# A change to a kernel

A Trainium2 kernel in raw Bass. Each change is traced through the code before it is run; then its result is given, and at the end why.

## The inputs

From the reference program:

~~~python
D_MODEL = 1024
BATCH = 1
SEQ = 256
DEPTH = 2
HEAD_DIM = 64
A_HEADS = 8
B_HEADS = 4
C_HEADS = 4
A_WIDTH = A_HEADS * HEAD_DIM
B_WIDTH = B_HEADS * HEAD_DIM
C_WIDTH = C_HEADS * HEAD_DIM
MIX_WIDTH = A_WIDTH + B_WIDTH + C_WIDTH
MOBA_BLOCK = 256
MOBA_TOPK = 3
MOBA_QCHUNK = 128
RET_CHUNK = 256
MLSTM_CHUNK = 128
PAD_MULT = 256
CONV_K = 4
RMS_EPS = 1e-6
HEAD_NORM_EPS = 1e-5
ROPE_BASE = 10000.0
SPLIT_SIZES = [A_WIDTH] * 4 + [B_WIDTH] * 4 + [C_WIDTH] * 5 + [C_HEADS, C_HEADS]
N_IN = sum(SPLIT_SIZES)
DEPTH_2 = 1
GRID_W = 64
D_MIX = D_MODEL
N_Q_HEADS = 8
N_KV_HEADS = 2
GQA_GROUP = N_Q_HEADS // N_KV_HEADS
ATTN_W = N_Q_HEADS * HEAD_DIM
KV_W = N_KV_HEADS * HEAD_DIM
LRU_W = D_MIX - ATTN_W
LRU_BLOCKS = 8
LRU_BW = LRU_W // LRU_BLOCKS
LRU_C = 8.0
CONV_W = 4
CONV_PAD_L = 2
ROPE_THETA = 10000.0
ROPE_HALF = HEAD_DIM // 2
Q_BLOCK = 128
N_EXPERTS = 32
TOP_K = 4
D_FF = D_MODEL
SWIGLU_ALPHA = 1.702
SWIGLU_LIMIT = 7.0
MOE_BLOCK = 256
NORM_EPS = 1e-5
def setup_inputs(seed=0):
    out = dict(first_inputs(seed))
    for name, value in second_inputs(seed + 1).items():
        if name != "x":
            out[name + "_2"] = value
    return out
def setup_inputs(seed=0):
    import zlib
    import numpy as np
    out = dict(_drawn_inputs(seed))
    spreads = {}
    factors = {'b_gate_2': 8.0, 'b_up_2': 24.172, 'b_down_2': 8.0}
    for name, (base, spread) in spreads.items():
        noise = np.random.default_rng([zlib.crc32(name.encode()), seed]).standard_normal(out[name].shape)
        drawn = base * np.exp(spread * noise) if base else spread * noise
        out[name] = __import__('jax').numpy.asarray(drawn.astype(out[name].dtype))
    for name, factor in factors.items():
        out[name] = (out[name] * factor).astype(out[name].dtype)
    return out
~~~

## The kernel

This version passes the check below. Parts that the changes do not touch are left out, as marked.

~~~python
from contextlib import ExitStack
import numpy as np
import concourse.bass as bass
from concourse import mybir
F32 = mybir.dt.float32
I32 = mybir.dt.int32
U32 = mybir.dt.uint32
ALU = mybir.AluOpType
ACT = mybir.ActivationFunctionType
AX = mybir.AxisListType.X
P = 128
D = 1024
S = 256
TC = S // P
KC = D // P
HD = 64
DEPTH = 2
A_HEADS, B_HEADS, C_HEADS = 8, 4, 4
LRU = 512
LC = LRU // P
# ... lines 21 to 27 stand in the diff
LRU_C, SWIGLU_ALPHA, SWIGLU_LIMIT = 8.0, 1.702, 7.0
RMS_EPS, HEAD_EPS, NORM_EPS = 1e-6, 1e-5, 1e-5
SCALE = HD ** -0.5
IN_GROUPS = [(4096, 264), (3072, 512), (0, 512), (512, 512), (3584, 512),
             (1024, 512), (1536, 512), (2048, 512), (2560, 512)]
# ... lines 33 to 49 stand in the diff
COL2 = {k: DEPTH * N_ROWS1 + v for k, v in
        {"norm1": 0, "conv_w": 8, "conv_b": 24, "ba": 28, "bi": 36, "lam": 44, "attn_g": 52, "lru_g": 56, "norm2": 60}.items()}
N_ROWS = DEPTH * N_ROWS1 + 68
N_ROW_LOADS, N_PARAM_LOADS = 3, 9 + 6
def shape_constants():
# ... lines 55 to 61 left out
    half = HD // 2
# ... lines 63 to 80 left out
    for name, fn in (("rope_cos", np.cos), ("rope_sin", np.sin)):
        cols = []
        for c in range(TC):
            tok = 128 * c + p
            for pos in (tok // 64, tok % 64):
                a = (pos.astype(f)[:, None] * inv[None, :]).astype(f)
# ... lines 87 to 94 stand in the diff
        at[k] = (pos, v.shape[1])
        pos += v.shape[1]
    return np.concatenate([v.astype(f) for v in t.values()], 1), at
def build(nc, ins, out):
    consts_at = ins["consts_at"]
    ctx = ExitStack()
    with ctx:
        def sb(name, shape, dt=F32):
            return ctx.enter_context(nc.sbuf_tensor(name, shape, dt))
        def sem(name):
            return ctx.enter_context(nc.semaphore(name))
        ring = sb("ring", [P, SLOTS + 2, SLOT])
# ... lines 107 to 112 left out
        def K(name):
            a, n = consts_at[name]
            return const[:, a:a + n]
        ident, ones = K("ident"), K("ones")
        x = sb("x", [P, TC, D])
        xn = sb("xn", [P, TC, D])
# ... lines 119 to 132 left out
        mem1 = sb("mem1", [P, 8 * S])
        mem2 = sb("mem2", [P, 4 * 260])
        mem3 = sb("mem3", [P, 8 * S])
        mem4 = sb("mem4", [P, C_HEADS * CAUSAL])
        mem5 = sb("mem5", [P, 6 * CAUSAL])
        vA = before(1, 2048, (TC, 512))
        vC = sb("vC", [P, TC, C_HEADS, HD + 1])
        cg = sb("cg", [P, TC, 264])
        vgB = before(0, 2048, (TC, 512))
        agT = before(0, 0, (4, S))
        eg = before(0, 1024, (4, S))
# ... lines 144 to 177 left out
        neg2, sum2, half_b = small[:, 80:88], small[:, 88:96], small[:, 192:208]
        def score_banks(pair):
            return PJ[0:2] if pair == 1 else SC
# ... lines 181 to 187 stand in the diff
            a = mem2[:, at[0]:at[0] + n]
            at[0] += n
            return a if len(shape) == 1 else a.rearrange("p (c n) -> p c n", c=shape[0])
        logits, mask, expL, gates, half_gates = (piece(TC, E) for _ in range(5))
# ... lines 192 to 199 stand in the diff
        gatesT = mem4[0:E, D:D + S]
# ... lines 201 to 222 stand in the diff
        xn_ready = sem("xn_ready")
        xw_ready = sem("xw_ready")
        tr_ready, tr_used = sem("tr_ready"), sem("tr_used")
        pj_ready, pj_used = sem("pj_ready"), sem("pj_used")
        sc_ready, sc_used = sem("sc_ready"), sem("sc_used")
        out_ready = sem("out_ready")
        act_arg, act_res = sem("act_arg"), sem("act_res")
        pow_arg, pow_res = sem("pow_arg"), sem("pow_res")
        probs_ready = sem("probs_ready")
        qkC_ready, rotB_ready = sem("qkC_ready"), sem("rotB_ready")
        yC_ready, yB_ready = sem("yC_ready"), sem("yB_ready")
        fills = sem("fills")
        dve_step = sem("dve_step")
        xc_ready, lru_w_in, lru_w_zero = sem("xc_ready"), sem("lru_w_in"), sem("lru_w_zero")
        qk_ready, lru_ready, y2_ready = sem("qk_ready"), sem("lru_ready"), sem("y2_ready")
        bias_in, bdown_in, wr_in = sem("bias_in"), sem("bdown_in"), sem("wr_in")
        mask_ready, gates_ready, count_ready = sem("mask_ready"), sem("gates_ready"), sem("count_ready")
# ... lines 240 to 246 stand in the diff
                self.eng, self.s, self.base, self.n = eng, s, base, 0
            def go(self, i):
                i.then_inc(self.s, 1)
                self.n += 1
            def wait(self):
                self.eng.wait_ge(self.s, self.base + self.n)
            def do(self, i):
                self.go(i)
                self.wait()
# ... lines 256 to 263 left out
        for name, key, pat in (("norm1_g_2", "norm1", "(c p) -> c p"), ("conv_w_2", "conv_w", "t (c p) -> (t c) p"),
# ... lines 265 to 268 left out
            src = ins[name][0].rearrange(pat, p=P)
# ... lines 270 to 277 left out
        slot_base = [DEPTH * n + 1 for n in in_loads]
        @block.sync
        def _(sp):
            sp.dma_start(x[:, 0, :], ins["x"][0, 0:P, :]).then_inc(x_in[0], 16)
            sp.dma_start(const[:, 0:2 * P], ins["consts"][:, 0:2 * P]).then_inc(ident_in, 16)
            def load(slot, dst, src):
                sp.dma_start(dst, src).then_inc(w_in_slot[slot], 16)
# ... lines 285 to 287 left out
            def slot_free(turn, l):
                if turn >= SLOTS:
                    sp.wait_ge(pj_ready, l * PJ_L + (PJ_0 + 2 * (turn - SLOTS + 1)))
                elif turn in (3, 4):
                    sp.wait_ge(out_ready, l * OUT_L + (OUT_0 - 4 + turn))
                else:
                    sp.wait_ge(pj_ready, l * PJ_L + [1, 3, 5, 0, 0, 1][turn])
                sp.sem_inc(load_begun, 1)
            for l in range(DEPTH):
                w_in, w_out = ins["w_in"][l], ins["w_out"][l]
                for turn in range(LAYER_TURNS - 1):
# ... lines 299 to 303 left out
                    if l == 0 and turn == 2:
                        sp.dma_start(const[:, 2 * P:], ins["consts"][:, 2 * P:]).then_inc(consts_in, 16)
                    if l == 0 and turn == 3:
                        for dst, src in param_loads:
                            sp.dma_start(dst, src).then_inc(params_in, 16)
                        sp.dma_start(gb_all[:, :, :], ins["gate_bias"].rearrange("l (g h) -> h l g", g=2),
                                     allow_slow_non_contiguous=True).then_inc(params_in, 16)
            for turn in range(BLOCK2_TURNS):
                slot_free(turn, DEPTH)
                if turn < len(IN2_GROUPS):
                    load_cols(turn, ins["w_in_2"][0], *IN2_GROUPS[turn])
# ... lines 315 to 354 stand in the diff
            sp.wait_ge(out_done, 16 * TC)
        @block.gpsimd
        def _(pool):
            def load(dst, src, s):
                pool.dma_start(dst, src).then_inc(s, 16)
            pool.memset(vC[:, :, :, HD:HD + 1], 1.0).then_inc(fills, 1)
# ... lines 361 to 364 left out
            def power(n, count):
                pool.wait_ge(pow_arg, count)
# ... lines 367 to 388 left out
            pool.wait_ge(xn_ready, DEPTH + 2)
# ... lines 390 to 392 left out
        def _(act):
            A = nc.scalar.activation
            act.dma_start(x[:, 1, :], ins["x"][0, P:2 * P, :]).then_inc(x_in[1], 16)
            for dst, src in row_loads:
                act.dma_start(dst, src).then_inc(rows_in, 16)
# ... lines 398 to 404 left out
            with act.Fori(0, DEPTH) as l:
# ... lines 406 to 408 left out
                def used(i):
                    i.then_inc(pj_used, 1)
# ... lines 411 to 504 left out
            for d in range(2):
                for g in range(2):
                    for h in range(2):
                        b = unit2(6 + 4 * d + 2 * g + h)
                        for j in range(2):
                            c = 2 * h + j
                            i = A(gate[d][g][:, c, :], b[:, S * j:S * (j + 1)], ACT.Tanh, scale=0.5,
                                  bias=half_b[:, 8 * g + 4 * d + c:8 * g + 4 * d + c + 1])
# ... lines 513 to 534 left out
            for dst, src in ((sqL, gate[0][0]), (sqA, ao)):
                arg2()
                A(dst[:, :, :], src[:, :, :], ACT.Square).then_inc(act_res, 1)
            squares(x_ready, 2 * DEPTH + 4, x, xn)
            arg2()
            for c in range(TC):
                i = A(expL[:, c, :], logits[:, c, :], ACT.Exp, bias=negL[:, c:c + 1])
# ... lines 542 to 564 stand in the diff
            i.then_inc(act_res, 1)
        @block.tensor
        def _(pe):
            mm = nc.tensor.matmul
            tp = nc.tensor.transpose
            def arrived(slot, n):
                pe.wait_ge(w_in_slot[slot], n * 16)
# ... lines 572 to 583 left out
            def causal_scores(b, stationary, moving, r):
                mm(b[:, 0:S], stationary[r:r + HD, 0:P], moving[r:r + HD, :], start=True, stop=True)
                return mm(b[:, S:CAUSAL], stationary[r:r + HD, P:S], moving[r:r + HD, P:S], start=True, stop=True,
                          skip_group_check=True)
            pe.sem_inc(pj_ready, PJ_0)
            pe.sem_inc(out_ready, OUT_0)
# ... lines 590 to 592 left out
            tp(TR[1][:, 0:n], rows[0:n, :], ident[0:n, 0:n]).then_inc(tr_ready, 1)
            with pe.Fori(0, DEPTH) as l:
                def pj(u):
                    if u >= 4:
                        pe.wait_ge(pj_used, l * PJ_L + (u - 3))
# ... lines 598 to 605 left out
                def group(g, kind, parts=(0, 1)):
                    slot, n = g % SLOTS, IN_GROUPS[g][1]
# ... lines 608 to 630 left out
                def a_out(pair):
                    b = sc([14, 17, 24, 25][pair])
                    pe.wait_ge(tr_used, l * TR_L + [9, 11, 13, 16][pair])
                    for kc in range(2):
                        for j in range(2):
                            h = 2 * pair + j
                            src = probT[:, j, 0:S] if kc == 0 else probT[:, j, S:CAUSAL]
# ... lines 638 to 684 left out
                for c in range(TC):
                    b = sc(8 + c)
                    for h in range(C_HEADS):
                        o = b[:, (HD + 1) * h:(HD + 1) * (h + 1)]
                        lhs = [wC[:, h, 0:P]] if c == 0 else [wC[:, h, P:S], wC[:, h, S:CAUSAL]]
                        for s, w in enumerate(lhs):
                            i = mm(o, w, vC[:, s, h, :], start=(s == 0), stop=(s == len(lhs) - 1),
                                   skip_group_check=True)
# ... lines 693 to 783 left out
            def group2(g, kind, u, parts=(0, 1)):
                slot, n = g, IN2_GROUPS[g][1]
# ... lines 786 to 830 left out
            def turn2(pair):
                pe.wait_ge(probs_ready, DEPTH * 4 + pair + 1)
                for j in range(2):
                    b = tr2()
                    for kc in range(2):
                        for c in range(TC):
                            i = tp(b[:, S * kc + P * c:S * kc + P * (c + 1)],
                                   p2[:, 2 * (pair % 2) + j, S * c + P * kc:S * c + P * (kc + 1)], ident)
                    i.then_inc(tr_ready, 1)
# ... lines 840 to 849 left out
            def attn_rows(ks, first):
                pe.wait_ge(y2_ready, 1 if first else 2)
# ... lines 852 to 866 left out
            pe.wait_ge(pj_used, DEPTH * PJ_L + 16)
# ... lines 868 to 871 left out
            def lru_rows(n):
# ... lines 873 to 875 left out
                i.then_inc(out_ready, 1)
# ... lines 877 to 879 left out
            attn_rows((1, 3), False).then_inc(out_ready, 1)
            pe.wait_ge(act_res, DEPTH * RES_L + 14)
            b = tr2()
            for s, sq in enumerate((sqA, sqL)):
                for c in range(TC):
                    for k in range(LC):
                        i = mm(b[:, 2 * s + c:2 * s + c + 1], sq[:, k, P * c:P * (c + 1)], ones[:, 0:1], start=(k == 0),
                               stop=(k == LC - 1), skip_group_check=True)
            i.then_inc(tr_ready, 1)
# ... lines 889 to 929 stand in the diff
                for k in range(KC):
                    i = mm(PJ[0][:, E * c:E * (c + 1)], hT[:, k, P * c:P * (c + 1)], wr[:, k, :],
                           start=(k == 0), stop=(k == KC - 1), skip_group_check=True)
            i.then_inc(out_ready, 1)
            for c in range(TC):
                for h in range(2):
                    mm(OUT[2 * c + h][:, :], ident, x[:, c, 512 * h:512 * (h + 1)], start=True, stop=False,
                       skip_group_check=True)
            pe.wait_ge(mask_ready, 1)
            before = K("before")
            counts, totals = PJ[0], PJ[1]
            mm(counts[:, 0:E], before, mask[:, 0, :], start=True, stop=True)
            mm(counts[:, E:2 * E], ones, mask[:, 0, :], start=True, stop=False, skip_group_check=True)
            mm(counts[:, E:2 * E], before, mask[:, 1, :], start=False, stop=True, skip_group_check=True).then_inc(out_ready, 1)
            mm(totals[:, 0:E], ones, mask[:, 0, :], start=True, stop=False, skip_group_check=True)
            mm(totals[:, 0:E], ones, mask[:, 1, :], start=False, stop=True, skip_group_check=True)
            for m in range(2):
                for c in range(TC):
                    i = mm(totals[E * m:E * (m + 1), E:E + 1], mask[:, c, :], ones[:, 0:1], start=(c == 0),
                           stop=(c == TC - 1), skip_group_check=True)
            i.then_inc(out_ready, 1)
            pe.wait_ge(gates_ready, 1)
            b = tr2()
            for c in range(TC):
# ... lines 954 to 960 stand in the diff
                i = mm(b[E * m:E * (m + 1), 0:1], before[0:E, 0:E], blocks_of[0:E, :], start=True, stop=True,
                       skip_group_check=True)
            i.then_inc(tr_ready, 1)
            b = tr2()
            for c in range(TC):
# ... lines 966 to 972 stand in the diff
                for h in range(2):
                    mm(OUT[2 * c + h][:, :], gatesT[:, P * c:P * (c + 1)], bdown[:, 512 * h:512 * (h + 1)],
                       start=False, stop=False, skip_group_check=True)
            pe.wait_ge(tr_used, tr_n[0])
            pe.wait_ge(tables_ready, 1)
# ... lines 978 to 1034 stand in the diff
            def bc(a, n):
                return a.unsqueeze(2).to_broadcast([a.shape[0], a.shape[1], n])
            for c in range(TC):
                v.wait_ge(x_in[c], 16)
                v.sem_inc(x_ready, 1)
# ... lines 1040 to 1042 left out
            with v.Fori(0, DEPTH) as l:
# ... lines 1044 to 1058 left out
                def gated(out, tanh, z):
                    return stt(out=out, in0=tanh, scalar=1.0, in1=z, op0=ALU.add, op1=ALU.mult)
                def head_norm(w, gate, nth, ready):
                    s = small[:, 128:136]
                    flat = yBC.rearrange("p (c h) d -> p c (h d)", c=TC)
# ... lines 1064 to 1078 left out
                ts(small[:, 0:2], small[:, 64:66], 1.0 / D, RMS_EPS, ALU.mult, ALU.add).then_inc(pow_arg, 1)
# ... lines 1080 to 1146 left out
                blocks = wC.rearrange("p h (j n) -> p h j n", j=3)[:, :, 0:3:2, :]
# ... lines 1148 to 1344 left out
            for c in range(TC):
# ... lines 1346 to 1356 left out
                table = lambda name: K(name)[:, HD * c:HD * (c + 1)]
# ... lines 1358 to 1441 left out
            v.wait_ge(pj_used, DEPTH * PJ_L + 16)
# ... lines 1443 to 1462 left out
            v.sem_inc(tr_used, 1)
# ... lines 1464 to 1466 left out
            v.sem_inc(tr_used, 1)
            v.wait_ge(out_ready, OUT_0 + OUT_L * DEPTH + 3)
            for banks, at, last in ((PJ, 32, False), (LB, 34, True)):
                for n in range(4):
                    c, h = n // 2, n % 2
                    if last:
                        v.wait_ge(out_ready, OUT_0 + OUT_L * DEPTH + 2 + n)
                    part = x[:, c, 512 * h:512 * (h + 1)]
                    i = stt(out=part, in0=banks[n][:, :], scalar=small[:, at + c:at + c + 1], in1=part, op0=ALU.mult,
                            op1=ALU.add)
# ... lines 1477 to 1483 stand in the diff
            turned_tokens(None)
            res.n += 2
# ... lines 1486 to 1488 left out
            for c in range(TC):
                i = stt(out=xn[:, c, :], in0=x[:, c, :], scalar=small[:, 32 + c:33 + c], in1=roww[:, :], op0=ALU.mult,
                        op1=ALU.mult)
                i.then_inc(xn_ready, 1) if c else st.go(i)
            v.wait_ge(out_ready, OUT_0 + OUT_L * DEPTH + 6)
# ... lines 1494 to 1504 left out
            st.do(v.tensor_copy(top_atf, top_at[:, :, :]))
            for k in range(TOPK):
# ... lines 1507 to 1515 stand in the diff
            result2()
            v.wait_ge(mask_ready, 1)
            st.do(tt(gates, expL, mask, ALU.mult))
            st.do(v.tensor_reduce(rsum, gates, AX, ALU.add))
            st.do(v.reciprocal(rsum, rsum))
            tt(gates, gates, bc(rsum, E), ALU.mult).then_inc(gates_ready, 1)
            v.wait_ge(gates_ready, 1)
            st.go(ts(half_gates, gates, 0.5, None, ALU.mult))
            v.wait_ge(out_ready, OUT_0 + OUT_L * DEPTH + 7)
# ... lines 1525 to 1527 left out
            st2 = st
            select(place[:, 0, 0:1], place[:, 1, 0:1], ex["sel"])
# ... lines 1530 to 1539 stand in the diff
            first = b[0:2 * E, 0:1]
            st.go(v.tensor_copy(block_0, first))
            st.go(tt(block_1, blocks_of, first, ALU.add))
# ... lines 1543 to 1549 stand in the diff
            tr2_done(ts(placeT, b[0:E, 0:S], slot_0[0:E, :], None, ALU.add))
# ... lines 1551 to 1605 stand in the diff
                        op1=ALU.add))
            v.wait_ge(roww_in, 48)
            for c in range(TC):
                for h in range(2):
# ... lines 1610 to 1612 left out
                    i.then_inc(x_ready, 1) if h else i.then_inc(dve_step, 1)
# ... lines 1614 to 1617 left out
def kernel(**inputs):
# ... lines 1619 to 1622 left out
    tables, where = shape_constants()
# ... lines 1624 to 1632 left out
~~~

## The check

Each version is built for the chip and then run in the instruction-level simulator with its race detector on. The run must end, and the outputs must be finite and agree with the reference within bounds. A version can fail by a data race, a semaphore race, a deadlock, NaN or inf, wrong values, a read of memory that it has not written, or a refusal by the build. The simulator fills memory that was never written with NaN and refuses most reads of bytes that still belong to an earlier tile.

## Change 1, to the kernel above

~~~diff
--- before.py
+++ after.py
@@ -21,7 +21,9 @@
 Q_HEADS, KV_HEADS = 8, 2
 E = 32
 TOPK = 4
-T = 64
+T = 32
+Q = P // T
+QD = D // Q
 SLOTS = 6
 SLOT = 4096
 CAUSAL = 3 * P
@@ -33,17 +35,18 @@
 LAYER_TURNS = 12
 IN2_GROUPS = [(768, 512), (512, 256), (0, 512), (1280, 512)]
 BLOCK2_TURNS = 6
-EXPERT_LOADS = [("w_gate_2", 0), ("w_gate_2", 1), ("w_up_2", 0), ("w_up_2", 1), ("w_down_2", 0), ("w_down_2", 1)]
+EXPERT_LOADS = [(w, q) for w in ("w_gate_2", "w_up_2", "w_down_2") for q in range(Q)]
 EXPERT_TURNS = len(EXPERT_LOADS)
 TR_L, PJ_L, SC_L = 16, 18, 27
 ARG_L, RES_L, POW_L = 8, 11, 3
 OUT_L = 4
 PJ_0, OUT_0 = 5, 2
 STEPS_L = 107
-BLOCK_STEPS = 4
-RING = SLOTS + 2
-RING_EXPERTS = 4
-MAX_BLOCKS = 48
+A_STEPS, B_STEPS = 3, 1
+RING = 18
+RING_EXPERTS = 3
+MAX_BLOCKS = 64
+TABLE = MAX_BLOCKS + S // T
 N_ROWS1 = 28
 COL1 = {"norm": 0, "conv_w": 8, "conv_b": 24}
 ROWS1 = (("norm", 8), ("conv_w", 16), ("conv_b", 4))
@@ -87,8 +90,9 @@
                 v = fn(a).astype(f)
                 cols += [-v, v] if name == "rope_sin" else [v, v]
         t[name] = np.concatenate(cols, 1)
-    t["iota64"] = np.tile(np.arange(T, dtype=f), (P, 2))
-    t["iota32"] = np.tile(np.arange(E, dtype=f), (P, 1))
+    t["slot_iota"] = np.tile(np.arange(T, dtype=f), (P, Q))
+    t["iota64"] = np.tile(np.arange(TABLE, dtype=f), (P, 1))
+    t["filled"] = np.tile(np.concatenate([[-1.0], T * np.arange(1, S // T)]).astype(f), (P, 1))
     t["row_head"] = np.concatenate([np.repeat((p == h).astype(f)[:, None], P, 1) for h in range(C_HEADS)], 1)
     at, pos = {}, 0
     for k, v in t.items():
@@ -181,7 +185,8 @@
         def lam(i):
             return small[:, 136 + 8 * i:144 + 8 * i]
         top_at = sb("top_at", [P, TC, 8], U32)
-        n_blocks, n_first, n_used = (sb(n, [P, E], I32) for n in ("n_blocks", "n_first", "n_used"))
+        n_blocks, n_first = sb("n_blocks", [P, E], I32), sb("n_first", [P, E], I32)
+        n_used_a, n_used_b = sb("n_used_a", [P, E], I32), sb("n_used_b", [P, E], I32)
         at = [0]
         def piece(*shape):
             n = int(np.prod(shape))
@@ -192,8 +197,8 @@
         top, top_atf, place = piece(TC, 8), piece(TC, 8), piece(TC, E)
         negL, rsum = piece(TC), piece(TC)
         nblk, ncum = piece(E), piece(E)
-        slot_at, slot_gate = piece(TC, MAX_BLOCKS), piece(TC, MAX_BLOCKS)
-        of_expert = piece(MAX_BLOCKS)[0:2 * E, :]
+        slot_at, slot_gate = piece(TC, TABLE), piece(TC, TABLE)
+        of_expert = piece(TABLE)[0:2 * E, :]
         blocks_of, block_0, block_1, slot_0, mine = (piece(1)[0:2 * E, :] for _ in range(5))
         totals = piece(E)
         n_total = sb("n_total", [P, 1], I32)
@@ -201,22 +206,30 @@
         placeT = mem4[0:E, D + S:D + 2 * S]
         bdown = mem4[0:E, 0:D]
         bias = const[0:2 * E, free_at:free_at + D]
-        xs_sb, xT, g_sb, tanh_g = (mem1[:, 512 * i:512 * (i + 1)] for i in range(4))
-        u_sb, h_sb, hT_sb, y_sb = (mem3[:, 512 * i:512 * (i + 1)] for i in range(4))
-        gT = mem5[:, 1024:1280]
-        sel = mem5[:, 1536:1664].rearrange("p (c n) -> p c n", c=TC)
-        selg = mem5[:, 1664:1920].rearrange("p (c n) -> p c n", c=TC)
-        bsel = mem5[0:2 * E, 1920:1984]
+        xs_sb, xT, g_sb, tanh_g, u_sb, h_sb, hT_sb, y_sb = (mem1[:, QD * i:QD * (i + 1)] for i in range(8))
+        hT_all = mem3[:, :]
+        flat = lambda a: a[:, :, :].rearrange("p c n -> p (c n)")
+        selg = flat(cg)[:, 0:TC * P].rearrange("p (c n) -> p c n", c=TC)
+        gT = flat(cg)[:, TC * P:TC * P + S]
+        in_use = vC[:, :, :, :].rearrange("p c h d -> p (c h d)")
+        sel = in_use[:, 0:TC * T].rearrange("p (c n) -> p c n", c=TC)
+        bsel = in_use[0:2 * E, TC * T:TC * T + T]
+        over = in_use[:, 128:128 + E * (S // T)].rearrange("p (e b) -> p e b", e=E)
+        over_of = in_use[0:2 * E, 128 + E * (S // T):128 + (E + 1) * (S // T)]
+        ring_half = [ring[:, n // 2, 2048 * (n % 2):2048 * (n % 2 + 1)] for n in range(16)]
+        ring_half += [x[:, :, :].rearrange("p c d -> p (c d)"), mem5[:, 0:2048]]
+        assert len(ring_half) == RING
         bank = [ctx.enter_context(nc.psum_tensor(f"bank{i}", [P, 512], F32)) for i in range(8)]
         PJ, TR, SC = bank[0:4], bank[4:6], bank[6:8]
         LB = [bank[6], bank[7], bank[4], bank[5]]
         OUT = [bank[2], bank[3], bank[6], bank[7]]
-        GXS, UXT, YHT, GTB = bank[0], bank[1], bank[4], bank[5]
+        GB, UB, YHT, XGB = bank[0], bank[1], bank[4], bank[5]
         x_in, consts_in = [sem(f"x_in{c}") for c in range(TC)], sem("consts_in")
         rows_in = sem("rows_in")
         ident_in = sem("ident_in")
         params_in, roww_in = sem("params_in"), sem("roww_in")
         w_in_slot = [sem(f"w_in_slot{i}") for i in range(SLOTS + 2)]
+        half_in = [sem(f"half_in{i}") for i in range(RING)]
         w_used = sem("w_used")
         load_begun = sem("load_begun")
         x_ready = sem("x_ready")
@@ -240,7 +253,7 @@
         tables_ready, first_ready = sem("tables_ready"), sem("first_ready")
         out_done = sem("out_done")
         ex = {n: sem("ex_" + n) for n in
-              ("sel", "xs", "xs_out", "xt", "xt_out", "g", "u", "gc", "eg", "h", "ht", "ht_out", "y", "y_out",
+              ("sel", "xs", "xs_out", "xt", "xt_out", "g", "u", "gc", "eg", "h", "ht", "ht_out", "hs", "y", "y_out",
                "selg", "gt", "gt_out", "bsel", "out")}
         class Steps:
             def __init__(self, eng, s, base=0):
@@ -315,40 +328,41 @@
                 else:
                     load_cols(turn, ins["w_out_2"][0], 512 * (turn - len(IN2_GROUPS)), 512)
             def load_turn(e, n):
-                name, h = EXPERT_LOADS[n % EXPERT_TURNS]
-                src = ins[name][0, e, 512 * h:512 * h + 512, :]
-                load(n % RING, ring[:, n % RING, :], src.rearrange("a (p c) n -> p (a c n)", p=P))
+                name, q = EXPERT_LOADS[n % EXPERT_TURNS]
+                src = ins[name][0, e, QD * q:QD * (q + 1), :]
+                sp.dma_start(ring_half[n % RING], src.rearrange("a (p c) n -> p (a c n)", p=P)).then_inc(half_in[n % RING], 16)
             def free_before_experts(n):
-                if n < 4:
-                    sp.wait_ge(pj_ready, PJ_0 + DEPTH * PJ_L + [2, 4, 6, 16][n])
-                elif n < 6:
-                    sp.wait_ge(out_ready, OUT_0 + OUT_L * DEPTH + n)
-                elif n == 6:
+                if n < 8:
+                    sp.wait_ge(pj_ready, PJ_0 + DEPTH * PJ_L + [2, 4, 6, 16][n // 2])
+                elif n < 12:
+                    sp.wait_ge(out_ready, OUT_0 + OUT_L * DEPTH + n // 2)
+                elif n < 14:
                     sp.wait_ge(x_ready, 2 * DEPTH + 6)
+                elif n < 16:
+                    sp.wait_ge(out_ready, OUT_0 + OUT_L * DEPTH + 6)
                 else:
-                    sp.wait_ge(out_ready, OUT_0 + OUT_L * DEPTH + 6)
+                    sp.wait_ge(xn_ready, DEPTH + 3)
+                    sp.wait_ge(out_ready, OUT_0 + OUT_L * DEPTH + 7)
             for n in range(RING):
                 free_before_experts(n)
                 sp.sem_inc(load_begun, 1)
                 load_turn(slice(n // EXPERT_TURNS, n // EXPERT_TURNS + 1), n)
-            def reload(e, turns):
+            def reload(e, one, turns):
                 for n in range(turns):
-                    if n % EXPERT_TURNS == 0:
-                        at = e + n // EXPERT_TURNS
-                        used = sp.value_load(n_used[0:1, bass.ds(at, 1) if n_is_reg else slice(at, at + 1)], min_val=0,
-                                             max_val=EXPERT_TURNS * MAX_BLOCKS)
-                    sp.wait_ge(w_used, used + (n % EXPERT_TURNS + 1))
+                    at = one(e + n // EXPERT_TURNS)
+                    t = n % EXPERT_TURNS
+                    if t in (0, 2 * Q):
+                        table = n_used_b if t else n_used_a
+                        used = sp.value_load(table[0:1, at], min_val=0, max_val=EXPERT_TURNS * MAX_BLOCKS)
+                    sp.wait_ge(w_used, used + (t + 1))
                     sp.sem_inc(load_begun, 1)
-                    ahead = (n + RING) // EXPERT_TURNS
-                    load_turn(bass.ds(e + ahead, 1) if n_is_reg else slice(e + ahead, e + ahead + 1), RING + n)
+                    load_turn(one(e + (n + RING) // EXPERT_TURNS), n + RING)
             round_turns = RING_EXPERTS * EXPERT_TURNS
             rounds, rest = divmod(E * EXPERT_TURNS - RING, round_turns)
-            sp.wait_ge(count_ready, 4)
+            sp.wait_ge(count_ready, 5)
             with sp.Fori(0, rounds) as turn:
-                n_is_reg = True
-                reload(turn * RING_EXPERTS, round_turns)
-            n_is_reg = False
-            reload(rounds * RING_EXPERTS, rest)
+                reload(turn * RING_EXPERTS, lambda e: bass.ds(e, 1), round_turns)
+            reload(rounds * RING_EXPERTS, lambda e: slice(e, e + 1), rest)
             for c in range(TC):
                 sp.wait_ge(x_ready, 2 * DEPTH + 7 + c)
                 sp.dma_start(out[0, P * c:P * (c + 1), :], xn[:, c, :]).then_inc(out_done, 16)
@@ -542,23 +556,34 @@
             i.then_inc(act_res, 1)
             act.sem_inc(ex["y_out"], 1)
             act.wait_ge(ex["xs"], 1)
-            by_chunk = lambda a: a.rearrange("q (p c) -> q c p", c=4)
-            as_chunks = lambda a: a.rearrange("q (c p) -> q c p", c=4)
-            A(as_chunks(xs_sb), by_chunk(GXS[:, :]), ACT.Copy).then_inc(ex["xs_out"], 1)
-            act.wait_ge(count_ready, 4)
-            blocks = act.value_load(n_total[0:1, 0:1], min_val=E, max_val=MAX_BLOCKS - 1)
-            with act.Fori(0, blocks) as j:
+            by_chunk = lambda a: a.rearrange("q (p c) -> q c p", c=2)
+            as_chunks = lambda a: a.rearrange("q (c p) -> q c p", c=2)
+            A(as_chunks(xs_sb), by_chunk(GB[:, 0:QD]), ACT.Copy).then_inc(ex["xs_out"], 1)
+            act.sem_inc(ex["ht_out"], 1)
+            act.wait_ge(count_ready, 5)
+            def gate_up(b, j):
+                act.wait_ge(ex["xs"], j + 2)
+                A(as_chunks(xs_sb), by_chunk(XGB[:, 0:QD]), ACT.Copy).then_inc(ex["xs_out"], 1)
                 act.wait_ge(ex["gc"], j + 1)
                 A(tanh_g, g_sb, ACT.Tanh, scale=SWIGLU_ALPHA / 2).then_inc(ex["eg"], 1)
-                act.wait_ge(ex["xs"], j + 2)
-                A(as_chunks(xs_sb), by_chunk(GXS[:, :]), ACT.Copy).then_inc(ex["xs_out"], 1)
                 act.wait_ge(ex["ht"], j + 1)
-                A(hT_sb, YHT[:, :], ACT.Copy).then_inc(ex["ht_out"], 1)
+                A(hT_all[:, bass.ds(b * QD, QD)], YHT[:, 0:QD], ACT.Copy).then_inc(ex["ht_out"], 1)
+            def down(b, j):
+                act.wait_ge(ex["ht_out"], j + 2)
                 act.wait_ge(ex["y"], j + 1)
-                A(y_sb, YHT[:, :], ACT.Copy).then_inc(ex["y_out"], 1)
+                A(hT_sb, hT_all[:, bass.ds(b * QD, QD)], ACT.Copy).then_inc(ex["hs"], 1)
+                act.wait_ge(ex["y"], j + 2)
+                A(y_sb, YHT[:, 0:QD], ACT.Copy).then_inc(ex["y_out"], 1)
+            with act.Fori(0, E) as e:
+                first = act.value_load(n_first[0:1, bass.ds(e, 1)], min_val=0, max_val=MAX_BLOCKS - 1)
+                count = act.value_load(n_blocks[0:1, bass.ds(e, 1)], min_val=1, max_val=S // T)
+                with act.Fori(0, count) as b:
+                    gate_up(b, first + b)
+                with act.Fori(0, count) as b:
+                    down(b, first + b)
             unread = ring[:, 0, 0:2 * D].rearrange("p (n d) -> p n d", n=4)
             for c in range(TC):
-                act.wait_ge(ex["out"], c + 1)
+                act.wait_ge(ex["out"], 1)
                 for h in range(2):
                     n = 2 * c + h
                     i = A(unread[:, n, :], OUT[n][:, :], ACT.Square, scale=D ** -0.5, accum_out=small[:, 64 + n:65 + n])
@@ -889,41 +914,44 @@
             pe.wait_ge(tr_used, tr_n[0])
             lru_rows(2)
             lru_rows(3)
-            def halves(f):
-                for n in range(2):
-                    i = f(n, slice(T * n, T * (n + 1)))
-                return i
-            def gather(begun=lambda i: None):
-                for c in range(TC):
-                    for n in range(2):
-                        i = mm(GXS[T * n:T * (n + 1), :], sel[:, c, :], xn[:, c, 512 * n:512 * (n + 1)], start=(c == 0),
+            used = lambda i: i.then_inc(w_used, 1)
+            quarter = [slice(T * q, T * (q + 1)) for q in range(Q)]
+            cols_of = [slice(QD * q, QD * (q + 1)) for q in range(Q)]
+            def gather(dst, begun=lambda i: None):
+                for c in range(TC):
+                    for q in range(Q):
+                        i = mm(dst[quarter[q], 0:QD], sel[:, c, :], xn[:, c, cols_of[q]], start=(c == 0),
                                stop=(c == TC - 1), skip_group_check=True)
-                        if c == 0 and n == 0:
+                        if c == 0 and q == 0:
                             begun(i)
                 return i
-            def turn4(dst, src):
-                for c in range(4):
-                    i = tp(dst[:, P * c:P * (c + 1)], src[:, P * c:P * (c + 1)], ident)
-                return i
-            def product(dst, slot, lhs, h, first, last, begun=lambda i: None):
-                w = ring[:, slot, :].rearrange("p (c n) -> p c n", c=4)
-                for c in range(4):
-                    for n in range(2):
-                        i = mm(dst[T * n:T * (n + 1), :], lhs[:, c, T * h:T * (h + 1)], w[:, c, 512 * n:512 * (n + 1)],
-                               start=(first and c == 0), stop=(last and c == 3), skip_group_check=True)
-                        if c == 0 and n == 0:
-                            begun(i)
+            def turn2(dst, src, begun=lambda i: None):
+                begun(tp(dst[:, 0:P], src[:, 0:P], ident))
+                return tp(dst[:, P:2 * P], src[:, P:2 * P], ident)
+            def product(dst, matrix, weights, lhs, biased):
+                lhs = lhs.rearrange("p (c q) -> p c q", c=2)
+                for h in range(Q):
+                    w = weights(Q * matrix + h).rearrange("p (c n) -> p c n", c=2)
+                    for c in range(2):
+                        for q in range(Q):
+                            i = mm(dst[quarter[q], 0:QD], lhs[:, c, quarter[h]], w[:, c, cols_of[q]],
+                                   start=(not biased and h == 0 and c == 0), stop=(h == Q - 1 and c == 1),
+                                   skip_group_check=True)
+                    if h < Q - 1:
+                        used(i)
                 return i
             def biases():
-                for m, dst in enumerate((GXS, UXT)):
-                    of = slice(E * m, E * (m + 1))
-                    i = halves(lambda n, at: mm(dst[at, :], bsel[of, :], bias[of, 512 * n:512 * (n + 1)],
-                                                start=True, stop=False, skip_group_check=True))
+                for q in range(Q):
+                    for m, dst in enumerate((GB, UB)):
+                        of = slice(E * m, E * (m + 1))
+                        mm(dst[quarter[q], 0:QD], bsel[of, :], bias[of, cols_of[q]], start=True, stop=False,
+                           skip_group_check=True)
+            def add_up():
+                for q, c in ((0, 0), (1, 1), (2, 0), (3, 1), (1, 0), (0, 1), (3, 0), (2, 1)):
+                    half = slice(QD * (q % 2), QD * (q % 2 + 1))
+                    i = mm(OUT[2 * c + q // 2][:, half], gT[quarter[q], P * c:P * (c + 1)], y_sb[quarter[q], :],
+                           start=False, stop=False, skip_group_check=True)
                 return i
-            def add_up(c):
-                return halves(lambda n, at: mm(OUT[2 * c + n][:, :], gT[at, P * c:P * (c + 1)], y_sb[at, :],
-                                               start=False, stop=False, skip_group_check=True))
-            chunked = lambda a: a.rearrange("p (c q) -> p c q", c=4)
             turn_tokens(x_ready, 2 * DEPTH + 6, x)
             pe.wait_ge(wr_in, 16)
             for c in range(TC):
@@ -954,7 +982,7 @@
                 i = tp(b[0:E, P * c:P * (c + 1)], gates[:, c, :], ident)
             i.then_inc(tr_ready, 1)
             pe.wait_ge(ex["sel"], 1)
-            gather().then_inc(ex["xs"], 1)
+            gather(GB).then_inc(ex["xs"], 1)
             pe.wait_ge(first_ready, 1)
             b = tr2()
             for m in range(2):
@@ -966,7 +994,7 @@
                 i = tp(b[0:E, P * c:P * (c + 1)], place[:, c, :], ident)
             i.then_inc(tr_ready, 1)
             pe.wait_ge(ex["xs_out"], 1)
-            turn4(UXT, xs_sb).then_inc(ex["xt"], 1)
+            turn2(UB, xs_sb).then_inc(ex["xt"], 1)
             pe.wait_ge(tr_used, tr_n[0] - 1)
             pe.wait_ge(bdown_in, 16)
             for c in range(TC):
@@ -978,57 +1006,63 @@
             b = tr2()
             for n, src in enumerate((placeT, gatesT)):
                 for c in range(TC):
-                    o = MAX_BLOCKS * (2 * n + c)
-                    i = mm(b[:, o:o + MAX_BLOCKS], src[:, P * c:P * (c + 1)], of_expert[0:E, :], start=True, stop=True,
+                    o = TABLE * (2 * n + c)
+                    i = mm(b[:, o:o + TABLE], src[:, P * c:P * (c + 1)], of_expert[0:E, :], start=True, stop=True,
                            skip_group_check=True)
             i.then_inc(tr_ready, 1)
             pe.wait_ge(tr_used, tr_n[0])
-            pe.wait_ge(count_ready, 4)
+            pe.wait_ge(count_ready, 5)
             pe.wait_ge(bias_in, 32)
-            def expert_block(j, turn, at):
-                def arrived_turn(t):
-                    n = EXPERT_TURNS * at + t
-                    before_experts = slot_base[n % RING] if n % RING < SLOTS else 0
-                    arrived(n % RING, turn * (RING_EXPERTS * EXPERT_TURNS // RING) + (before_experts + n // RING + 1))
-                    return n % RING
-                used = lambda i: i.then_inc(w_used, 1)
+            pe.sem_inc(ex["y"], 1)
+            def gate_up(first, j, weights):
                 pe.wait_ge(ex["xt_out"], j + 1)
                 pe.wait_ge(ex["bsel"], j + 1)
+                pe.wait_ge(ex["h"], j + 1)
                 biases()
-                used(product(GXS, arrived_turn(0), chunked(xT), 0, False, False))
-                product(GXS, arrived_turn(1), chunked(xT), 1, False, True).then_inc(ex["g"], 1)
-                used(product(UXT, arrived_turn(2), chunked(xT), 0, False, False, used))
-                product(UXT, arrived_turn(3), chunked(xT), 1, False, True).then_inc(ex["u"], 1)
-                pe.wait_ge(ex["gc"], j + 1)
+                product(GB, 0, weights, xT, True).then_inc(ex["g"], 1)
                 pe.wait_ge(ex["sel"], j + 2)
-                gather(used).then_inc(ex["xs"], 1)
+                pe.wait_ge(ex["gt_out"], first + 1)
+                gather(XGB, used).then_inc(ex["xs"], 1)
+                product(UB, 1, weights, xT, True).then_inc(ex["u"], 1)
+                pe.wait_ge(ex["xs_out"], j + 2)
+                turn2(XGB, xs_sb, used).then_inc(ex["xt"], 1)
+                pe.wait_ge(ex["h"], j + 2)
+                pe.wait_ge(ex["y_out"], first + 1)
+                pe.wait_ge(ex["ht_out"], j + 1)
+                turn2(YHT, h_sb).then_inc(ex["ht"], 1)
+            def down(last, j, weights):
                 pe.wait_ge(ex["y_out"], j + 1)
                 pe.wait_ge(ex["gt_out"], j + 1)
-                add_up(0)
-                pe.wait_ge(ex["h"], j + 1)
-                turn4(YHT, h_sb).then_inc(ex["ht"], 1)
-                add_up(1)
-                pe.wait_ge(ex["xs_out"], j + 2)
-                turn4(UXT, xs_sb).then_inc(ex["xt"], 1)
-                pe.wait_ge(ex["ht_out"], j + 1)
-                used(product(YHT, arrived_turn(4), chunked(hT_sb), 0, True, False))
-                product(YHT, arrived_turn(5), chunked(hT_sb), 1, False, True).then_inc(ex["y"], 1)
+                add_up()
+                pe.wait_ge(ex["ht_out"], last + 1)
+                pe.wait_ge(ex["hs"], j + 1)
+                product(YHT, 2, weights, hT_sb, False).then_inc(ex["y"], 1)
                 pe.wait_ge(ex["selg"], j + 1)
-                for c in range(TC):
-                    i = tp(GTB[:, P * c:P * (c + 1)], selg[:, c, :], ident)
-                    i.then_inc(ex["gt"], 1) if c else used(i)
+                pe.wait_ge(ex["xt_out"], last + 1)
+                used(tp(XGB[:, 0:P], selg[:, 0, :], ident))
+                tp(XGB[:, P:2 * P], selg[:, 1, :], ident).then_inc(ex["gt"], 1)
+            def expert(e, at, turn):
+                first = pe.value_load(n_first[0:1, e], min_val=0, max_val=MAX_BLOCKS - 1)
+                count = pe.value_load(n_blocks[0:1, e], min_val=1, max_val=S // T)
+                def weights(t):
+                    n = EXPERT_TURNS * at + t
+                    pe.wait_ge(half_in[n % RING], (turn * (RING_EXPERTS * EXPERT_TURNS // RING) + (n // RING + 1)) * 16)
+                    return ring_half[n % RING]
+                with pe.Fori(0, count) as b:
+                    gate_up(first, first + b, weights)
+                with pe.Fori(0, count) as b:
+                    down(first + count, first + b, weights)
             with pe.Fori(0, E // RING_EXPERTS) as turn:
                 for at in range(RING_EXPERTS):
-                    e = turn * RING_EXPERTS + at
-                    first = pe.value_load(n_first[0:1, bass.ds(e, 1)], min_val=0, max_val=MAX_BLOCKS - 1)
-                    count = pe.value_load(n_blocks[0:1, bass.ds(e, 1)], min_val=1, max_val=S // T)
-                    with pe.Fori(0, count) as b:
-                        expert_block(first + b, turn, at)
+                    expert(bass.ds(turn * RING_EXPERTS + at, 1), at, turn)
+            turn = E // RING_EXPERTS
+            for at in range(E % RING_EXPERTS):
+                e = turn * RING_EXPERTS + at
+                expert(slice(e, e + 1), at, turn)
             blocks = pe.value_load(n_total[0:1, 0:1], min_val=E, max_val=MAX_BLOCKS - 1)
             pe.wait_ge(ex["y_out"], blocks + 1)
             pe.wait_ge(ex["gt_out"], blocks + 1)
-            for c in range(TC):
-                add_up(c).then_inc(ex["out"], 1)
+            add_up().then_inc(ex["out"], 1)
         @block.vector
         def _(v):
             tt, ts, stt = v.tensor_tensor, v.tensor_scalar, v.scalar_tensor_tensor
@@ -1477,7 +1511,7 @@
                     i.then_inc(x_ready, 1) if last and h else st.go(i)
                 st.wait()
             v.wait_ge(x_ready, 2 * DEPTH + 6)
-            iota = K("iota64")
+            iota = K("slot_iota")
             def select(at0, at1, ready):
                 st2.go(ts(sel[:, 0, :], iota[:, 0:T], at0, None, ALU.is_equal))
                 ts(sel[:, 1, :], iota[:, 0:T], at1, None, ALU.is_equal).then_inc(ready, 1)
@@ -1507,9 +1541,9 @@
                 for c in range(TC):
                     at = top_atf[:, c, k:k + 1]
                     if k == 0:
-                        i = ts(mask[:, c, :], K("iota32"), at, None, ALU.is_equal)
+                        i = ts(mask[:, c, :], K("iota64")[:, 0:E], at, None, ALU.is_equal)
                     else:
-                        i = stt(out=mask[:, c, :], in0=K("iota32"), scalar=at, in1=mask[:, c, :], op0=ALU.is_equal, op1=ALU.add)
+                        i = stt(out=mask[:, c, :], in0=K("iota64")[:, 0:E], scalar=at, in1=mask[:, c, :], op0=ALU.is_equal, op1=ALU.add)
                     i.then_inc(mask_ready, 1) if (k, c) == (TOPK - 1, TC - 1) else st.go(i)
                 if k < TOPK - 1:
                     st.wait()
@@ -1530,10 +1564,9 @@
             v.wait_ge(out_ready, OUT_0 + OUT_L * DEPTH + 8)
             st.go(v.tensor_copy(mine, PJ[1][0:2 * E, E:E + 1]))
             st.do(v.tensor_copy(totals, PJ[1][:, 0:E]))
-            st.do(ts(blocks_of, mine, float(T), 1.0, ALU.is_gt, ALU.add))
-            for b in range(2, S // T):
-                i = stt(out=blocks_of, in0=mine, scalar=float(T * b), in1=blocks_of, op0=ALU.is_gt, op1=ALU.add)
-                i.then_inc(first_ready, 1) if b == S // T - 1 else st.do(i)
+            st.do(ts(over_of, K("filled")[0:2 * E, :], mine, None, ALU.is_lt))
+            v.tensor_reduce(blocks_of, over_of, AX, ALU.add).then_inc(first_ready, 1)
+            v.wait_ge(first_ready, 1)
             b = tr2()
             tr2_done(v.tensor_copy(gatesT, b[0:E, 0:S]))
             b = tr2()
@@ -1543,7 +1576,7 @@
             tr2_done(ts(slot_0, first, float(T), None, ALU.mult))
             st.wait()
             v.wait_ge(tr_used, n_tr[0])
-            blocks = iota[:, 0:MAX_BLOCKS]
+            blocks = K("iota64")
             st.do(ts(of_expert, blocks[0:2 * E, :], block_0, None, ALU.is_ge))
             stt(out=of_expert, in0=blocks[0:2 * E, :], scalar=block_1, in1=of_expert, op0=ALU.is_lt, op1=ALU.mult).then_inc(tables_ready, 1)
             b = tr2()
@@ -1551,55 +1584,67 @@
             st.go(tt(bsel[:, :], ident[0:2 * E, 0:1].to_broadcast([2 * E, T]), ident[0:2 * E, E:E + 1].to_broadcast([2 * E, T]),
                      ALU.add))
             v.wait_ge(ex["xt"], 1)
-            v.tensor_copy(xT, UXT[:, :]).then_inc(ex["xt_out"], 1)
+            v.tensor_copy(xT, UB[:, 0:QD]).then_inc(ex["xt_out"], 1)
             st.wait()
             v.sem_inc(ex["bsel"], 1)
+            v.sem_inc(ex["h"], 1)
             st.go(v.memset(y_sb, 0.0))
             st.go(v.memset(gT, 0.0))
-            st.do(ts(nblk, totals, float(T), None, ALU.is_gt))
-            for b in range(2, S // T):
-                st.do(stt(out=nblk, in0=totals, scalar=float(T * b), in1=nblk, op0=ALU.is_gt, op1=ALU.add))
+            st.do(tt(over, K("filled").unsqueeze(1).to_broadcast([P, E, S // T]), bc(totals, S // T), ALU.is_lt))
+            st.do(v.tensor_reduce(nblk, over, AX, ALU.add))
             st.go(v.tensor_tensor_scan(ncum, ones[:, 0:E], nblk, 0.0, ALU.mult, ALU.add))
-            ts(n_blocks[:, :], nblk, 1.0, None, ALU.add).then_inc(count_ready, 1)
+            v.tensor_copy(n_blocks[:, :], nblk).then_inc(count_ready, 1)
             st.wait()
-            st.do(tt(ncum, ncum, K("iota32"), ALU.add))
             tt(n_first[:, :], ncum, nblk, ALU.subtract).then_inc(count_ready, 1)
-            ts(n_total[:, :], ncum[:, E - 1:E], 1.0, None, ALU.add).then_inc(count_ready, 1)
-            ts(n_used[:, :], ncum, float(EXPERT_TURNS), None, ALU.mult).then_inc(count_ready, 1)
+            v.tensor_copy(n_total[:, :], ncum[:, E - 1:E]).then_inc(count_ready, 1)
+            st.do(ts(totals, ncum, float(EXPERT_TURNS), -2.0 * Q, ALU.mult, ALU.add))
+            stt(out=n_used_a[:, :], in0=nblk, scalar=-float(Q), in1=totals, op0=ALU.mult, op1=ALU.add).then_inc(count_ready, 1)
+            ts(n_used_b[:, :], ncum, float(EXPERT_TURNS), -float(EXPERT_TURNS), ALU.mult, ALU.add).then_inc(count_ready, 1)
             b = tr2()
-            tables = b[:, 0:4 * MAX_BLOCKS].rearrange("p (n c j) -> p n c j", n=2, c=TC)
-            st.go(stt(out=slot_at, in0=blocks.unsqueeze(1).to_broadcast([P, TC, MAX_BLOCKS]), scalar=-float(T),
+            tables = b[:, 0:4 * TABLE].rearrange("p (n c j) -> p n c j", n=2, c=TC)
+            st.go(stt(out=slot_at, in0=blocks.unsqueeze(1).to_broadcast([P, TC, TABLE]), scalar=-float(T),
                       in1=tables[:, 0, :, :], op0=ALU.mult, op1=ALU.add))
             tr2_done(ts(slot_gate, tables[:, 1, :, :], 0.5, None, ALU.mult))
             st.wait()
             v.wait_ge(tr_used, n_tr[0])
-            v.wait_ge(count_ready, 4)
+            v.wait_ge(count_ready, 5)
             v.sem_inc(ex["gt_out"], 1)
-            blocks = v.value_load(n_total[0:1, 0:1], min_val=E, max_val=MAX_BLOCKS - 1)
             st_main = st.base + st.n
-            with v.Fori(0, blocks) as j:
-                st2 = Steps(v, dve_step, j * BLOCK_STEPS + st_main)
+            chunked = lambda a: a.rearrange("q (c p) -> q p c", c=2)
+            natural = lambda a: a.rearrange("q (p c) -> q p c", c=2)
+            def gate_up(j, step):
+                st2 = Steps(v, dve_step, step)
                 v.wait_ge(ex["xs"], j + 1)
-                select(slot_at[:, 0, bass.ds(j + 1, 1)], slot_at[:, 1, bass.ds(j + 1, 1)], ex["sel"])
+                for c in range(TC):
+                    i = ts(sel[:, c, :], iota[:, 0:T], slot_at[:, c, bass.ds(j + 1, 1)], None, ALU.is_equal)
+                    i.then_inc(ex["sel"], 1) if c else st2.go(i)
+                v.wait_ge(ex["g"], j + 1)
+                ts(g_sb, GB[:, 0:QD], SWIGLU_LIMIT, None, ALU.min).then_inc(ex["gc"], 1)
+                v.wait_ge(ex["eg"], j + 1)
+                st2.go(gated(g_sb, tanh_g, g_sb))
+                of = of_expert[0:2 * E, bass.ds(j + 1, 1)].to_broadcast([2 * E, T])
+                v.tensor_copy(bsel, of).then_inc(ex["bsel"], 1)
+                v.wait_ge(ex["u"], j + 1)
+                st2.do(ts(u_sb, UB[:, 0:QD], SWIGLU_LIMIT, -SWIGLU_LIMIT, ALU.min, ALU.max))
+                stt(out=chunked(h_sb), in0=natural(u_sb), scalar=1.0, in1=natural(g_sb), op0=ALU.add,
+                    op1=ALU.mult).then_inc(ex["h"], 1)
+                v.wait_ge(ex["xt"], j + 2)
+                v.tensor_copy(xT, XGB[:, 0:QD]).then_inc(ex["xt_out"], 1)
+                assert st2.n == A_STEPS, f"A_STEPS = {st2.n}"
+            def down(j):
                 for c in range(TC):
                     i = ts(selg[:, c, :], iota, slot_at[:, c, bass.ds(j, 1)], slot_gate[:, c, bass.ds(j, 1)], ALU.is_equal,
                            ALU.mult)
-                    i.then_inc(ex["selg"], 1) if c else st2.go(i)
-                v.wait_ge(ex["g"], j + 1)
-                ts(g_sb, GXS[:, :], SWIGLU_LIMIT, None, ALU.min).then_inc(ex["gc"], 1)
-                v.wait_ge(ex["eg"], j + 1)
-                st2.go(gated(g_sb, tanh_g, g_sb))
-                v.wait_ge(ex["u"], j + 1)
-                st2.do(ts(u_sb, UXT[:, :], SWIGLU_LIMIT, -SWIGLU_LIMIT, ALU.min, ALU.max))
-                stt(out=h_sb.rearrange("q (c p) -> q p c", c=4), in0=u_sb.rearrange("q (p c) -> q p c", c=4), scalar=1.0,
-                    in1=g_sb.rearrange("q (p c) -> q p c", c=4), op0=ALU.add, op1=ALU.mult).then_inc(ex["h"], 1)
-                of = of_expert[0:2 * E, bass.ds(j + 1, 1)].to_broadcast([2 * E, T])
-                v.tensor_copy(bsel[:, :], of).then_inc(ex["bsel"], 1)
-                v.wait_ge(ex["xt"], j + 2)
-                v.tensor_copy(xT, UXT[:, :]).then_inc(ex["xt_out"], 1)
+                    i.then_inc(ex["selg"], 1) if c else i.then_inc(dve_step, B_STEPS)
                 v.wait_ge(ex["gt"], j + 1)
-                v.tensor_copy(gT, GTB[:, 0:S]).then_inc(ex["gt_out"], 1)
-                assert st2.n == BLOCK_STEPS, f"BLOCK_STEPS = {st2.n}"
+                v.tensor_copy(gT, XGB[:, 0:S]).then_inc(ex["gt_out"], 1)
+            with v.Fori(0, E) as e:
+                first = v.value_load(n_first[0:1, bass.ds(e, 1)], min_val=0, max_val=MAX_BLOCKS - 1)
+                count = v.value_load(n_blocks[0:1, bass.ds(e, 1)], min_val=1, max_val=S // T)
+                with v.Fori(0, count) as b:
+                    gate_up(first + b, first * (A_STEPS + B_STEPS) + b * A_STEPS + st_main)
+                with v.Fori(0, count) as b:
+                    down(first + b)
             res.n += 1
             res.wait()
             powered(stt(out=small[:, 0:2], in0=small[:, 64:68:2], scalar=NORM_EPS, in1=small[:, 65:69:2], op0=ALU.add,
~~~

### Trace

1. The diff in order.
- Constants: T 64→32, Q=4, QD=256, 12 loads per expert, RING=18 half slots, RING_EXPERTS=3, MAX_BLOCKS=64, TABLE=72.
- Tables: `slot_iota` [P,128], `iota64` [P,72], `filled` [P,8].
- SBUF names: `n_used_a/b`; eight 256-column pieces of `mem1`; `hT_all` on `mem3`; `selg`, `gT` on `cg`; `sel`, `bsel`, `over`, `over_of` on `vC`; `ring_half` over `ring`, `x`, `mem5`.
- PSUM: GB, UB, YHT, XGB = banks 0, 1, 4, 5. Semaphores: `half_in`, `ex["hs"]`.
- SP: half loads and `reload`. ACT, PE, DVE: one `gate_up` loop, then one `down` loop, per expert.
- DVE tables: block counts by compare and reduce; five `count_ready` increments.

2. Block counts. `filled` = [-1, 32, 64, ..., 224], compared `is_lt` with the total. Total 0 gives 1, 32 gives 1, 33 gives 2, 256 gives 8. With 1024 assignments over k non-empty experts, the sum is at most 64 - k/32, so at most 63. That fits `MAX_BLOCKS - 1`. The highest table index is 63+7+1 = 71, inside 72.

3. Sizes. `mem2` pieces: 320 + 96 + 4 + 64 + 288 + 72 + 5 + 32 = 881 of 1040. `vC` holds 520 columns; `sel` ends at 64, `bsel` at 96, `over` at 384, `over_of` at 392. `cg` holds 528; `gT` ends at 512. `mem1` and `mem3` hold 8*256 = 2048 each. PSUM tables take 288 of 512. `mem5` holds 2304, 2048 used. Const growth is 48 columns (192 B), plus one [P,E] tile. Where `free_at` starts is left out.

4. Layout. A half load puts row 256q+2p+c at partition p, chunk c. `by_chunk` reads column 2p+c of each quarter into chunk c, and `turn2` gives xT[p, 128c + 32h + slot]. `lhs[:, c, quarter[h]]` therefore meets rows 256h+2p+c. `h_sb` uses the same permutation. Output quarter q holds columns 256q onward; `add_up` sends it to bank OUT[2c+q//2], half q%2. Correct.

5. Does the accumulation survive the start flags? The four quarters of GB start at partitions 0, 32, 64, 96. The Trainium skill's PSUM page gives the cleared region as bank × written quadrant, so each quarter's start clears only its own bits. With biases, start is in `biases()` and the product has none; YHT starts at h=0, c=0. OUT was opened by the identity matmuls, and `add_up` never starts. It closes.

6. Row tiles in `add_up`. The TensorE page says different row tiles may run concurrently, and the PSUM page forbids two of them in one bank at once. The order is OUT[0], OUT[2], OUT[1], OUT[3] with row tiles 0, 1, 2, 3, then OUT[0] with row tile 1. The fifth reuses tile 1, so it follows the second matmul; the first, equally long and issued earlier, completes no later by the in-order completion rule. The sixth (tile 0, OUT[2]) comes after the fifth, whose tile the second had to leave. The same holds for OUT[1] and OUT[3]. No overlap.

7. `w_used`. `gate_up`: 3 from GB, 1 at the gather's first matmul, 3 from UB, 1 at the first transpose = 8. `down`: 3+1 = 4. For first F and count n, turn t<8 is last used at 12F + 8(n-1) + t+1. `n_used_a` = 12(F+n) - 8 - 4n = 12F+8n-8. Turns 8..11 need 12F+8n+4(n-1)+(t-8)+1 = 12F+12n-12+t+1, which is `n_used_b` + t+1. Both match, and both are at least 0.

8. Ring. 384 loads - 18 = 366 = 10*36 + 6. The round's last trip: turn 9, n=35, expert 27+53//12 = 31. The rest: expert 30+(n+18)//12 = 31, turns 6..11. PE's last trip, turn 10, at=1, t=11: n=23, slot 5, count 20+1+1 = 22; slots 0..5 receive 22 loads. Exact. Each slot has its own semaphore, and the reload waits for the slot's last use.

9. First fills. Slots 0..7 keep the old waits, two halves each. Half 16 is `x`: its last PE read, `mm(OUT[2 * c + h][:, :], ident, x[...])`, precedes the matmul that raises `out_ready` to +7. The DVE read is guarded by `xn_ready, DEPTH + 3`. Is DEPTH+3 reached? The printed increment is one per norm (`i.then_inc(xn_ready, 1) if c`); the increments in the layers, between the models and in block 2 are left out, so the total cannot be formed. Half 17, `mem5`, rests on the same waits, and its block-2 names are left out.

10. PE and DVE in `gate_up`. j=0: xt_out, bsel, h are each 1. PE writes GB and UB, raises g. DVE wrote `sel` after `xs`≥1, before waiting for g, so sel≥2 is met. The XGB gather waits `gt_out`≥F+1, the value after F downs. ACT copies on xs≥2; PE transposes over XGB only after xs_out≥2. DVE rewrites `bsel` after g, when `biases()` has completed. `h_sb` is rewritten after u≥j+1, behind the previous `turn2(YHT, h_sb)` in PE order. xT is rewritten after xt≥j+2, behind both products. GB and UB are rewritten only after h≥j+2. No cycle.

11. `down`, with last = F+n. ACT waits ht_out≥j+2 for its own copy, then y≥j+1; the initial `pe.sem_inc(ex["y"], 1)` serves j=0 and later values mean product j-1 has finished reading `hT_sb`. PE waits hs, y_out, gt_out, `ht_out`≥last+1 (1+last increments) and xt_out≥last+1 (the same). `y_sb` is overwritten after y≥j+2, and that product follows `add_up`. `gT` is overwritten after gt≥j+1, behind the same `add_up`. For j=0 both are zeroed before `v.sem_inc(ex["gt_out"], 1)`. Middle trip, F=5, n=2, j=6: y_out≥7, ht_out≥8, xt_out≥8; all are met.

12. `hT_all`: ACT writes slice b of at most 7 and reads it after its own semaphore wait; the next expert overwrites it after ACT's wait for y≥j+2, whose product waited for `hs`. `dve_step`: 3n + n per expert, matching `first * (A_STEPS + B_STEPS) + b * A_STEPS`; the n count in `gate_up` is 3.

13. `count_ready`: n_blocks, n_first, n_total, a, b = 5, as waited for. `totals` is overwritten after `over` was read, and `st.do` waits before `n_used_a` reads it. `blocks_of` is covered by `v.wait_ge(first_ready, 1)`. The new PE name `turn2` shadows the attention helper only after its section has been emitted.

14. End: y_out and gt_out ≥ blocks+1, one `add_up` raises out to 1, and ACT waits for 1. ACT's scratch `ring[:, 0, ...]` is past its last weight read.

15. No printed line gives a failure. The riskiest new access is the weight load over `x`, closed for PE by `out_ready` +7 and for DVE by `xn_ready` DEPTH+3, whose total is unseen; if that value were never reached, a hang would come first. The counts, the layout and every handshake agree, so the forecast is a pass.

Verdict before the run: it passes the check (chance of passing: 77 in 100).

### Result

The version failed with a data race.

~~~text
PsumBankConflict: PSUM bank conflict (core 0): PE WRITE(bank2) and the earlier PE WRITE(bank2) both use PSUM bank 2, partitions 0-31, and nothing orders them: the earlier instruction is PE instruction #1274 and engine PE is only synchronized with PE instructions through #1269. PSUM collision: two Tensor Engine matmuls from different row tiles (stationary operands at SBUF partitions 0 and 32, tiling mode 32x128) write the same PSUM bank quadrant (partitions 0-127 and 0-127) without ordering. The PE array runs different row tiles of one tiling mode concurrently; on trn2 this is NRT error 1004 (PSUM_COLLISION) at 4 or more fp32 columns per matmul and silently wrong sums at 1-2 columns.
Prior Instruction I-2221 :  PE Matmult wait:S[ex_gt_out]>=R[PE_tmp_2217] out=[dt.float32@bank2_set:[[512, 128], [1, 256]]] in=[dt.float32@mem1_set+1792:[[2048, 32], [1, 256]], dt.float32@cg_set+256:[[528, 32], [1, 128]]] start_tensor_calc=False stop_tensor_calc=False tile_size=(32, 128) tile_position=(0, 0) 
Current Instruction I-2225 :  PE Matmult out=[dt.float32@bank2_set+256:[[512, 128], [1, 256]]] in=[dt.float32@mem1_set+67328:[[2048, 32], [1, 256]], dt.float32@cg_set+17152:[[528, 32], [1, 128]]] start_tensor_calc=False stop_tensor_calc=False tile_size=(32, 128) tile_position=(32, 0) 
~~~

## Trying a fix

The earlier write, I-2221, is `add_up`'s first matmul: quarter 0, row tile 0, `OUT[0]` (bank2). The current one, I-2225, is its fifth: quarter 1, row tile 32, the other half of bank2. Recounting from #1274 gives four transposes, #1270 to #1273, then #1269, the last UB matmul, which the wait on `ex["h"]` covers. Nothing later is waited for. Step 6 took in-order completion for this order; the message rejects that. The order list with `OUT[2 * c + q // 2]` set it off: two quarters share each bank, where formerly one half did. Matmuls six to eight repeat it on `OUT[2]`, `OUT[1]`, `OUT[3]`. A repair must make PE wait for the first four. A bank per quarter would alter left-out readers; `biases()` already separates its row tiles by bank.

~~~diff
--- before.py
+++ after.py
@@ -255,5 +255,5 @@
         ex = {n: sem("ex_" + n) for n in
               ("sel", "xs", "xs_out", "xt", "xt_out", "g", "u", "gc", "eg", "h", "ht", "ht_out", "hs", "y", "y_out",
-               "selg", "gt", "gt_out", "bsel", "out")}
+               "selg", "gt", "gt_out", "bsel", "out", "added")}
         class Steps:
             def __init__(self, eng, s, base=0):
@@ -947,9 +947,13 @@
                         mm(dst[quarter[q], 0:QD], bsel[of, :], bias[of, cols_of[q]], start=True, stop=False,
                            skip_group_check=True)
-            def add_up():
-                for q, c in ((0, 0), (1, 1), (2, 0), (3, 1), (1, 0), (0, 1), (3, 0), (2, 1)):
+            def add_up(j):
+                for n, (q, c) in enumerate(((0, 0), (1, 1), (2, 0), (3, 1), (1, 0), (0, 1), (3, 0), (2, 1))):
+                    if n == 4:
+                        pe.wait_ge(ex["added"], j + 1)
                     half = slice(QD * (q % 2), QD * (q % 2 + 1))
                     i = mm(OUT[2 * c + q // 2][:, half], gT[quarter[q], P * c:P * (c + 1)], y_sb[quarter[q], :],
                            start=False, stop=False, skip_group_check=True)
+                    if n == 3:
+                        i.then_inc(ex["added"], 1)
                 return i
             turn_tokens(x_ready, 2 * DEPTH + 6, x)
@@ -1034,5 +1038,5 @@
                 pe.wait_ge(ex["y_out"], j + 1)
                 pe.wait_ge(ex["gt_out"], j + 1)
-                add_up()
+                add_up(j)
                 pe.wait_ge(ex["ht_out"], last + 1)
                 pe.wait_ge(ex["hs"], j + 1)
@@ -1063,5 +1067,5 @@
             pe.wait_ge(ex["y_out"], blocks + 1)
             pe.wait_ge(ex["gt_out"], blocks + 1)
-            add_up().then_inc(ex["out"], 1)
+            add_up(blocks).then_inc(ex["out"], 1)
         @block.vector
         def _(v):
~~~

The fourth matmul's increment covers the first four, and each later four use distinct banks. Calls are separated by `y_out`, which follows the product behind the previous `add_up`. Counts are j+1 in `down` and blocks+1 at the end, one increment per call, so no wait starves. One semaphore and one register expression are added. What remains is a second fault in `down`, the reloads or the unseen `xn_ready` total, which the early stop may have hidden. Chance of passing: 75 in 100.

The patched version deadlocked.

~~~text
DeadlockException: Deadlock detected!
simulate(): machine quiescent with 42 timeline(s) still parked — deadlock:
  core 0 I-204: parked on SemWait { wait: SyncWait { sync_type: semaphore, id: 136, ant_name: Some("xn_ready"), wait_mode: sem_ge_imm, wait_value: Some(5), wait_reg: None }, receive_overhead_ns: 0 }
  core 0 I-2387: parked on DeviceAcquire { device: Engine { engine: PE, component: WAIT_STAGE }, role: OTHER, parts: DeviceParts { mask: 65535, mode: 0 } }
  core 0 I-2387: parked on SemWait { wait: SyncWait { sync_type: semaphore, id: 131, ant_name: Some("half_in16"), wait_mode: sem_ge_reg, wait_value: None, wait_reg: Some("PE_tmp_2334") }, receive_overhead_ns: 29 }
  core 0 I-2388: parked on DeviceAcquire { device: Engine { engine: PE, component: WAIT_STAGE }, role: OTHER, parts: DeviceParts { mask: 65535, mode: 0 } }
[cut]
~~~

### A second try, on top of the first

The first try held: no bank conflict is reported, and PE has passed expert 0's `down`. A second fault that the race hid now shows. I-204 is parked on `xn_ready` at 5, which is `DEPTH + 3` in `free_before_experts`, for n≥16. PE's I-2387 waits for `half_in16`, the load of `x` behind that wait: turn 4 of the second expert. The message is cut there. The second norm's printed increment is already past, so the total stays below 5. The pool's wait for `DEPTH + 2` passed before the change, so it is at least 4. Likely that printed increment is the fourth and last, one per norm. The change set a count one too high. The repair must wait for the increment behind the DVE's last norm read of `x`: `DEPTH + 2`. Step 9 left this total open.

~~~diff
--- before.py
+++ after.py
@@ -342,5 +342,5 @@
                     sp.wait_ge(out_ready, OUT_0 + OUT_L * DEPTH + 6)
                 else:
-                    sp.wait_ge(xn_ready, DEPTH + 3)
+                    sp.wait_ge(xn_ready, DEPTH + 2)
                     sp.wait_ge(out_ready, OUT_0 + OUT_L * DEPTH + 7)
             for n in range(RING):
~~~

The count 4 is reachable, so SP issues halves 16 and 17 and then the reloads. The read of `x` stays guarded: `out_ready` +7 follows the identity matmuls and `mask_ready`, which the DVE raises after the norm. Reload and `w_used` counts agree by recount. What can still fail is a left-out user of `x` or `mem5` after these waits, or a fault in the reload rounds that no run has reached yet. Chance of passing: 75 in 100.

The patched version passed the check.

The pass confirms both patches together: the wait on `ex["added"]` orders the bank's two row tiles, and `xn_ready` reaches 4. The patched version was not run on a chip. Both faults are cured; the last four matmuls of `add_up` now wait for the first four. `DEPTH + 2` was partly a guess at left-out increments, and the pass does not show which norm raises the fourth.

## Why change 1 failed

The Trainium skill's PSUM page decides the first fault: software must order matmuls of different row tiles of one tiling mode that write one quadrant of one bank. Before the change, `OUT[2 * c + n]` with T=64 gave each bank one row tile of `add_up`. Whether this pair, with three matmuls between, overlaps on a chip was not tried.

The second fault's rule: a wait for at least a count must ask for no more increments than can come without the waiter's later work. If fewer come, or a missing one needs that work, the wait never ends. Before the change, no expert load waited for `xn_ready`.

The trace in hindsight. Step 6 found the right place and rule and then closed it wrongly: "completes no later by the in-order completion rule. ... No overlap." The TensorE page says that matmuls of different row tiles overlap while still starting and ending in program order, so completion order does not by itself keep two writes apart. Nor does the reuse of tile 1: by the same page the drain of one matmul overlaps the fill of the next, so the fifth may enter before the second has finished. The printed tuple has (0, 0) and (1, 0), both `OUT[0]`, and no `wait_ge` inside `add_up`; that was enough to forecast the failure.

Step 9 left the `DEPTH + 3` count open, and the later runs settle it: the deadlock shows that 5 is not reached, and the patched version's pass shows that 4 is. Step 15 was wrong that "No printed line gives a failure" and that "every handshake" agrees: the tuple in `add_up` gives the first fault, and the wait for 5 is the second. The race came before the hang because halves 0 to 15 do not wait for that count, so the first expert reached `add_up` before PE needed half 16.

Step 5 is sound on start flags but does not bear on row tiles. The recounts in steps 2, 7 and 8 hold.

To carry over. When a change makes matmuls of one tiling mode, with stationary operands at different start partitions (0, 32, 64, 96), write the same quadrant of one PSUM bank, accumulating or not, list bank, quadrant and row tile per matmul. Require that a wait or an explicit drain orders two row tiles that share a bank and quadrant, or give each its own bank; spacing or tile reuse does not count. When it adds a wait for a count, total the increments that can come before the waiter's own work is needed.
